# A change to a kernel

A Trainium2 kernel in raw Bass. Each change is traced through the code before it is run; then its result is given, and at the end why.

## The inputs

From the reference program:

~~~python
D_MODEL = 1024
BATCH = 1
SEQ = 1024
DEPTH = 1
CHUNK = 64
D_MIX = D_MODEL
POOL_WIDTH = D_MIX // 2
POOL_WINDOWS = (2, 4, 8, 16)
POOL_GROUPS = len(POOL_WINDOWS)
POOL_CH = POOL_WIDTH // POOL_GROUPS
HEAD_DIM = 64
N_Q_HEADS = (D_MIX - POOL_WIDTH) // HEAD_DIM
N_KV_HEADS = 2
Q_PER_KV = N_Q_HEADS // N_KV_HEADS
WINDOW = 128
N_WIN_CHUNKS = WINDOW // CHUNK
D_FF = 4 * D_MODEL
Q_WIDTH = N_Q_HEADS * HEAD_DIM
KV_WIDTH = N_KV_HEADS * HEAD_DIM
IN_WIDTH = POOL_WIDTH + Q_WIDTH + 2 * KV_WIDTH
NORM_EPS = 1e-6
MASK_VALUE = -1e30
kernel_name = "hybrid_pool_swa_sink_alibi_trunk"
_drawn_inputs = setup_inputs
def setup_inputs(seed: int = 0) -> dict:
    key = jax.random.key(seed)
    ks = jax.random.split(key, 12)
    f32 = jnp.float32
    x = jax.random.normal(ks[0], (BATCH, SEQ, D_MODEL), f32)
    norm1_g = 1.0 + 0.05 * jax.random.normal(ks[1], (DEPTH, D_MODEL), f32)
    w_in = jax.random.normal(ks[2], (DEPTH, D_MODEL, IN_WIDTH), f32) * D_MODEL ** -0.5
    pool_w = jax.random.normal(ks[3], (DEPTH, POOL_GROUPS, POOL_CH, POOL_CH), f32) * POOL_CH ** -0.5
    pool_scale = 1.0 + 0.1 * jax.random.normal(ks[4], (DEPTH, POOL_WIDTH), f32)
    q_norm_g = 1.0 + 0.05 * jax.random.normal(ks[5], (DEPTH, HEAD_DIM), f32)
    k_norm_g = 1.0 + 0.05 * jax.random.normal(ks[6], (DEPTH, HEAD_DIM), f32)
    sinks = 0.5 * jax.random.normal(ks[7], (DEPTH, N_Q_HEADS), f32)
    w_out = jax.random.normal(ks[8], (DEPTH, D_MIX, D_MODEL), f32) * D_MIX ** -0.5
    norm2_g = 1.0 + 0.05 * jax.random.normal(ks[9], (DEPTH, D_MODEL), f32)
    w_up = jax.random.normal(ks[10], (DEPTH, D_MODEL, D_FF), f32) * D_MODEL ** -0.5
    w_down = jax.random.normal(ks[11], (DEPTH, D_FF, D_MODEL), f32) * D_FF ** -0.5
    return {"x": x, "norm1_g": norm1_g, "w_in": w_in, "pool_w": pool_w,
            "pool_scale": pool_scale, "q_norm_g": q_norm_g, "k_norm_g": k_norm_g,
            "sinks": sinks, "w_out": w_out, "norm2_g": norm2_g,
            "w_up": w_up, "w_down": w_down}
def setup_inputs(seed=0):
    import zlib
    import numpy as np
    out = dict(_drawn_inputs(seed))
    spreads = {}
    factors = {'q_norm_g': 7.525, 'k_norm_g': 7.373, 'sinks': 8.0}
    for name, (base, spread) in spreads.items():
        noise = np.random.default_rng([zlib.crc32(name.encode()), seed]).standard_normal(out[name].shape)
        drawn = base * np.exp(spread * noise) if base else spread * noise
        out[name] = __import__('jax').numpy.asarray(drawn.astype(out[name].dtype))
    for name, factor in factors.items():
        out[name] = (out[name] * factor).astype(out[name].dtype)
    return out
~~~

## The kernel

This version passes the check below. Parts that the changes do not touch are left out, as marked.

~~~python
import concourse.bass as bass
from concourse import mybir
from contextlib import ExitStack
F32 = mybir.dt.float32
F32R = mybir.dt.float32r
BF16 = mybir.dt.bfloat16
ALU = mybir.AluOpType
ACT = mybir.ActivationFunctionType
AX = mybir.AxisListType
P = 128
BANK = 512
HI, LO = 0, 1
def hybrid_trunk(nc, x, x_T, columns, w_in, pool_w, w_out, norm2_g, w_up, w_down, out):
    SEQ, D = x.shape[1], x.shape[2]
    IN_W = w_in.shape[2]
    GROUPS = pool_w.shape[1]
    POOL_W = GROUPS * P
    HD = 64
    NQ = (IN_W - POOL_W - 2 * P) // HD
    D_FF = w_up.shape[2]
    CHUNK = HD
    Q_W = NQ * HD
    KT = D // P
    NT = SEQ // P
    NCH = 2 * NT
    PAIRS = NQ // 2
    WINDOWS = [2 << g for g in range(GROUPS)]
    HALO = WINDOWS[-1]
    EPS = 1e-6
    MASK = -1e30
    NF = D_FF // P
    NCK = NF // 2
    HALF = SEQ // 2
    KH = KT // 2
    ORDER = [h * KH + m for m in range(KH) for h in range(2)]
    assert KT == 8 and NT == 8 and PAIRS == 4 and IN_W == POOL_W + Q_W + 2 * P and D == 2 * BANK
    x_t = x[0].rearrange("(t p) d -> t p d", p=P)
    out_t = out[0].rearrange("(t p) d -> t p d", p=P)
# ... lines 39 to 42 left out
    x1_keep = nc.dram_tensor("x1_keep", [NT, P, D], F32, kind="Internal").ap()
    h_keep = nc.dram_tensor("h_keep", [7, NCK, P, HALF], F32, kind="Internal").ap()
    with ExitStack() as ctx:
        def sem(name):
            return ctx.enter_context(nc.semaphore(name))
        base = nc.sbuf_base + -nc.sbuf_base % 64
        def place(name, kb, shape, dtype):
            t = nc.alloc_sbuf_tensor_at(name, shape, dtype, offset=base + kb * 1024)
            return t[tuple(slice(None) for _ in shape)]
        X_AT = {(0, 1): 0, (0, 0): 16, (1, 0): 32, (1, 1): 48}
        xs = {q: place(f"xs{q[0]}{q[1]}", kb, [P, 2, KH, HALF], F32R) for q, kb in X_AT.items()}
        def act(part, kh, t, parts=slice(0, P)):
            return xs[kh, t // KH][parts, part, :, (t % KH) * P:(t % KH + 1) * P]
        def act_f(part, kh, t, parts=slice(0, P)):
            return act(part, kh, t, parts).bitcast(F32)
        WGT = 2 * KT * IN_W
# ... lines 59 to 61 left out
        FREE = 16320
        mem = place("mem", 144, [P, FREE], F32)
        at = [0]
        def take(words):
            a = at[0]
            at[0] += words
            assert at[0] <= FREE
            return a
        def view(a, words):
            return mem[:, a:a + words]
        KV_W = 2 * P
        UB = HALO + P
# ... lines 74 to 103 left out
        W_OUT_SLOT = [0, 1, 2, 3, 4, 0, 1, 4]
        dist = view(a_ws, P)
        resid = ([view(a_x + i * D, D) for i in range(2)] + [view(a_A + i * D, D) for i in range(2)]
                 + [view(a_B + i * D, D) for i in range(4)])
# ... lines 108 to 110 left out
        cols = small(KT + GROUPS + 2 + PAIRS)
# ... lines 112 to 115 left out
        NH = NQ + 2
# ... lines 117 to 135 left out
        s_op = [place(f"s_op{i}", kb, [P, 2, 2, HALF], F32R) for i, kb in enumerate((16, 0, 136))]
        b_op = [place(f"b_op{i}", kb, [P, 2, 2, BANK], F32R) for i, kb in enumerate((24, 8, 128))]
        b_sum = [place(f"b_sum{i}", kb, [P, 2, BANK], F32) for i, kb in enumerate((184, 188))]
        bank = [ctx.enter_context(nc.psum_tensor(f"bank{i}", [P, BANK], F32)) for i in range(8)]
        KV_B, Q_B, U_B = 2, 3, 4
        XT_B = [[5, 6], [1, 7]]
        UT_B, QT_B, KT_B = 0, 1, 7
        MIX_B, SC_B, OUT_B = 0, [5, 6], 7
        TOK_B = [2, 3, 4, 0]
# ... lines 145 to 150 left out
        stored = sem("stored")
# ... lines 152 to 172 left out
        mix_done, mix_hi, mix_lo = sem("mix_done"), sem("mix_hi"), sem("mix_lo")
        scores_done, biased, max_ready, negmax_ready, gap_ready = (sem(n) for n in (
            "scores_done", "biased", "max_ready", "negmax_ready", "gap_ready"))
        exp_done, denom_ready, inv_ready, probs_ready = (sem(n) for n in (
            "exp_done", "denom_ready", "inv_ready", "probs_ready"))
        pT_done, pT_copied, pv_done, att_hi, att_lo = (sem(n) for n in (
            "pT_done", "pT_copied", "pv_done", "att_hi", "att_lo"))
        tok_done, tok_added = sem("tok_done"), sem("tok_added")
        w_hi, w_lo = sem("w_hi"), sem("w_lo")
        w_diff_ready, w_one_ready, w_two_ready, w_four_ready = (sem(n) for n in (
            "w_diff_ready", "w_one_ready", "w_two_ready", "w_four_ready"))
        b12_kept, t_step, t_hi, t_lo = sem("b12_kept"), sem("t_step"), sem("t_hi"), sem("t_lo")
        up_done, act_read, dve_read = sem("up_done"), sem("act_read"), sem("dve_read")
        relu_done, h_ready, h_sum = sem("relu_done"), sem("h_ready"), sem("h_sum")
        op_hi, op_lo, b_summed = sem("op_hi"), sem("op_lo"), sem("b_summed")
        dn_group, dn_done, dn_evac = sem("dn_group"), sem("dn_done"), sem("dn_evac")
        KV_COLS, Q_COLS, U_COLS = slice(POOL_W + Q_W, IN_W), slice(POOL_W, POOL_W + Q_W), slice(0, POOL_W)
        PIECES = {0: (KV_COLS, Q_COLS, U_COLS), 1: (slice(POOL_W, IN_W), U_COLS)}
        def w_pieces(k):
            return PIECES.get(k, (slice(0, IN_W),))
        def w_count(k, cols=U_COLS):
            done = sum(len(w_pieces(j)) for j in range(k))
            return done + 1 + min(i for i, c in enumerate(w_pieces(k)) if c.start <= cols.start and cols.stop <= c.stop)
        NTOK = 2 * NT
        FIRST_XT = [(0, 0), (0, 1), (1, 0), (1, 1)]
        UP = ("M1", "M7", "M6", "M4", "M5", "M2", "M3")
        X_OP = {"M1": xs[0, 0], "M2": xs[1, 0], "M3": xs[1, 1], "M7": xs[0, 1], **t_op}
        SEQ = ([(c, m) for c in range(2) for m in ("M1", "M2")] + [(c, "M7") for c in range(2)]
               + [(0, "M6"), (0, "M4"), (0, "M5"), (1, "M6"), (0, "M3"), (1, "M4"), (1, "M5"), (2, "M1"), (1, "M3")]
               + [(c, m) for c in range(2, NCK) for m in UP if (c, m) != (2, "M1")])
        N_UP = len(SEQ)
        PQR = ((3, 5, 2), (0, 6, 4))
        A22, E, A11, C, DD, SA, SB, A12, A21 = range(9)
        def h_row(c, h):
            return h_set[c % 2][:, h, :] if h < 7 else h_mid[:, h - 7, :]
        def done_at(c, m):
            return SEQ.index((c, m)) + 1
        def act_at(c, m):
            return sum(1 for d in SEQ[:done_at(c, m)] if d[1] in ("M1", "M7", "M6", "M3"))
        def xt_bank(T, i):
            return bank[XT_B[T % 2][i]]
        def xT_count(T, i):
            return FIRST_XT.index((T, i)) + 1 if T < 2 else 2 * T + i + 1
        def weight_block(n):
            c, m = SEQ[n]
            r = raw[c % 2]
            return {"M1": r[:, 0:KH, 0:P], "M6": r[:, 0:KH, 0:P], "M2": r[:, KH:KT, 0:P], "M3": r[:, KH:KT, 0:P],
                    "M5": r[:, 0:KH, P:2 * P], "M4": r[:, KH:KT, P:2 * P], "M7": w_diff[c % 2]}[m]
        DOWN = ((SA, "B11", None, None, ((1, 0, ALU.add), (1, 1, ALU.subtract))),
                (SB, "B11", "B12", ALU.add, ((1, 1, ALU.add),)),
                (A11, "B12", "B22", ALU.subtract, ((0, 1, ALU.add), (1, 1, ALU.add))),
                (C, "B22", None, None, ((0, 0, ALU.subtract), (0, 1, ALU.add))),
                (DD, "B11", "B22", ALU.add, ((0, 0, ALU.add), (1, 1, ALU.add))),
                (A22, "B21", "B11", ALU.subtract, ((0, 0, ALU.add), (1, 0, ALU.add))),
                (E, "B21", "B22", ALU.add, ((0, 0, ALU.add),)))
        SUMMED = [p for p in range(7) if DOWN[p][2]]
        NG = NCK // 2
        DOWN_BANK = ((3, 5, 2, 1), (0, 6, 4, 7))
        def group_rows(q, g):
            return d_raw[q][:, 2 * g:2 * g + 2, :]
        def tile(t):
            return slice(t * P, (t + 1) * P)
        block = ctx.enter_context(nc.Block())
        @block.sync
        def _(sp):
            def load_xT(t):
                if t >= 2:
                    sp.wait_ge(xT_lo, xT_count(t - 2, 1))
                sp.dma_start(xT_slot[t % 2], x_T[t]).then_inc(xT_in[t % 2], 16)
            def load_x(t):
                if t >= 1:
                    sp.wait_ge(sumsq_ready, t)
                sp.dma_start(x_tok, x_t[t]).then_inc(x_tok_in, 16)
            def load_w_in(k):
                if k >= 6:
                    sp.wait_ge(w_in_lo, w_count(k - 6))
                sp.dma_start(w_in_stage[k % 6], w_in_k[k]).then_inc(w_in_in[k % 6], 16)
            def load_w_out(k):
                slot = W_OUT_SLOT[k]
                if slot in W_OUT_SLOT[:k]:
                    sp.wait_ge(rows_lo, W_OUT_SLOT.index(slot) + 1)
                dst, done = w_out_stage[slot], w_out_in[slot]
                if k < KT // 2:
                    sp.dma_start(dst, w_out_k[k]).then_inc(done, 16)
                else:
                    for s in range(2):
                        r = POOL_W + (s * PAIRS + k - KT // 2) * HD
                        sp.dma_start(dst[s * HD:(s + 1) * HD, :], w_out[0, r:r + HD, :]).then_inc(done, 16)
            def load_raw(c):
                sp.dma_start(raw[c % 2], w_up_k[:, :, c * 2 * P:(c + 1) * 2 * P]).then_inc(raw_in[c % 2], 16)
            def keep_x1(t):
                sp.wait_ge(tok_added, 2 * t + 2)
                sp.dma_start(x1_keep[ORDER[t]], resid[t]).then_inc(x1_kept[t // 2], 16)
            def keep_h(c):
                sp.wait_ge(h_sum, 5 * c + 3)
                sp.dma_start(h_keep[0:5, c].rearrange("i p n -> p i n"), h_set[c % 2][:, 0:5, :]).then_inc(h_first_kept[c % 2], 16)
                sp.wait_ge(h_sum, 5 * c + 5)
                sp.dma_start(h_keep[5:7, c].rearrange("i p n -> p i n"), h_set[c % 2][:, 5:7, :]).then_inc(h_rest_kept[c % 2], 16)
# ... lines 271 to 284 left out
            def load_d(q, g):
                i, k = int(q[1]) - 1, int(q[2]) - 1
                js = slice(2 * g, 2 * g + 2)
                sp.dma_start(d_raw[q][:, js, :], w_down_i[i][:, js, k * BANK:(k + 1) * BANK]).then_inc(d_in[q][g], 16)
            def bring_x1(t):
                sp.dma_start(resid[t], x1_keep[t]).then_inc(x1_back[t // KH], 16)
            def store_out(i, k):
                for st in range(KH):
                    t = KH * i + st
                    sp.dma_start(out_t[t][:, k * BANK:(k + 1) * BANK],
                                 resid[t][:, k * BANK:(k + 1) * BANK]).then_inc(stored, 16)
            load_xT(0)
            for k in range(6):
# ... lines 298 to 321 left out
            for t in range(2):
                sp.dma_start(resid[t], x_t[ORDER[t]]).then_inc(resid_in[t], 16)
            sp.wait_ge(uT_done, NT)
            sp.wait_ge(kT_done, NT)
            sp.wait_ge(values_ready, NT)
            for t in range(2, 4):
                sp.dma_start(resid[t], x_t[ORDER[t]]).then_inc(resid_in[t], 16)
            sp.wait_ge(mix_done, NT)
            sp.wait_ge(scores_done, 2 * NT)
            sp.wait_ge(biased, 2 * NT)
            sp.dma_start(norm2_row, norm2_g.to_broadcast([P, D])).then_inc(norm2_in, 16)
            for t in range(4, NT):
                sp.dma_start(resid[t], x_t[ORDER[t]]).then_inc(resid_in[t], 16)
            sp.wait_ge(pv_done, NT)
            load_raw(0)
# ... lines 337 to 358 left out
            for G in range(5, 7 * NG):
# ... lines 360 to 365 left out
                if G == 5:
                    for i in range(2):
                        sp.wait_ge(h_rest_kept[i], 16 * NCK // 2)
                        sp.wait_ge(h_first_kept[i], 16 * NCK // 2)
                    for m in range(KH):
                        sp.wait_ge(x1_kept[m], 32)
                if 5 <= G < 9:
                    bring_x1(KH + G - 5)
                if 10 <= G < 18:
                    load_d("B22", G - 10)
                if 15 <= G < 19:
                    bring_x1(G - 15)
                if 26 <= G < 34:
                    sp.wait_ge(b_summed, 2 * NG)
                    load_d("B21", G - 26)
                if G == 4 * NG + 6:
                    sp.wait_ge(dn_evac, 4 * 4)
                    store_out(0, 1)
                if G == 5 * NG + 6:
                    sp.wait_ge(dn_evac, 5 * 4)
                    store_out(1, 1)
                if G == 6 * NG + 6:
                    sp.wait_ge(dn_evac, 6 * 4)
                    store_out(1, 0)
            for st in range(KH):
                sp.wait_ge(dn_evac, 6 * 4 + st + 1)
                sp.dma_start(out_t[st][:, 0:BANK], resid[st][:, 0:BANK]).then_inc(stored, 16)
            sp.wait_ge(stored, 16 * NTOK)
        @block.gpsimd
        def _(pool):
            nc.gpsimd.memset(ident, 0.0).then_inc(setup_pool, 1)
            nc.gpsimd.memset(minus_half, -0.5).then_inc(setup_pool, 1)
            pool.wait_ge(setup_pool, 2)
            nc.gpsimd.affine_select(out=ident, in_=ident, compare_op=ALU.not_equal, fill=1.0, base=0,
                                    pattern=[[-1, P]], channel_multiplier=1).then_inc(setup_pool, 1)
            for s in range(2):
                pool.wait_ge(setup_pool, 3 + s)
                nc.gpsimd.iota(dist[s * HD:(s + 1) * HD, :], [[-1, P]], base=CHUNK, channel_multiplier=1,
                               allow_small_or_imprecise_dtypes=True).then_inc(setup_pool, 1)
            pool.wait_ge(setup_pool, 5)
            nc.gpsimd.iota(edge, [[0, GROUPS], [1, HALO]], base=1, channel_multiplier=0,
                           allow_small_or_imprecise_dtypes=True).then_inc(setup_pool, 1)
            pool.wait_ge(setup_pool, 6)
            def inverse_rms(T):
                pool.wait_ge(sumsq_ready, T + 1)
                nc.gpsimd.tensor_scalar(out=var[:, T:T + 1], in0=ssq[:, T:T + 1], scalar1=1.0 / D, scalar2=EPS,
                                        op0=ALU.mult, op1=ALU.add).then_inc(var_ready, 1)
                pool.wait_ge(var_ready, T + 1)
                nc.gpsimd.tensor_tensor(out=rinv[:, T:T + 1], in0=var[:, T:T + 1], in1=minus_half[:, 0:1],
                                        op=ALU.pow).then_inc(rinv_ready, 1)
            def window_sums(t):
# ... lines 417 to 423 left out
                for n, (dst, d0, src, s0, g0, shift) in enumerate(sums):
# ... lines 425 to 427 left out
                    nc.gpsimd.tensor_tensor(out=dst[:, d0:d0 + cnt, lo:UB], in0=src[:, s0:s0 + cnt, lo:UB],
                                            in1=src[:, s0:s0 + cnt, lo - shift:UB - shift],
                                            op=ALU.add).then_inc(win_step, 1)
            def head_squares(t):
                pool.wait_ge(q_copied, t + 1)
                pool.wait_ge(kv_copied, t + 1)
                qk = qkv[:, 0:Q_W + P]
                nc.gpsimd.tensor_tensor(out=squares, in0=qk, in1=qk, op=ALU.mult).then_inc(squares_ready, 1)
            def head_inverse_rms(t):
                pool.wait_ge(h_ssq_ready, t + 1)
                nc.gpsimd.tensor_scalar(out=h_var, in0=h_ssq, scalar1=1.0 / HD, scalar2=EPS,
                                        op0=ALU.mult, op1=ALU.add).then_inc(h_var_ready, 1)
                pool.wait_ge(h_var_ready, t + 1)
                nc.gpsimd.tensor_tensor(out=h_rinv, in0=h_var, in1=minus_half, op=ALU.pow).then_inc(h_rinv_ready, 1)
            def weight_sums(c, first=True, last=True):
                r = raw[c % 2]
                w11, w12, w21, w22 = (r[:, k:k + KH, f:f + P] for f in (0, P) for k in (0, KH))
                if first:
# ... lines 446 to 449 left out
                    pool.wait_ge(w_diff_ready, c + 1)
                    nc.gpsimd.tensor_tensor(out=w21, in0=w21, in1=w22, op=ALU.add).then_inc(w_one_ready, 1)
                if last:
                    pool.wait_ge(w_one_ready, c + 1)
# ... lines 454 to 479 left out
            def down_sum(G):
                p, g = divmod(G, NG)
                _, qa, qb, op, _ = DOWN[p]
                pool.wait_ge(d_in[qa][g], 16)
                pool.wait_ge(d_in[qb][g], 16)
                if G == SUMMED[0] * NG:
                    for i in range(2):
                        pool.wait_ge(h_first_kept[i], 16 * NCK // 2)
                pool.wait_ge(op_lo, 2 * (G - 1))
                nc.gpsimd.tensor_tensor(out=b_sum[G % 2], in0=group_rows(qa, g), in1=group_rows(qb, g),
                                        op=op).then_inc(b_summed, 1)
# ... lines 491 to 496 left out
        def _(sc):
            def sum_squares(T, src):
                if T >= 1:
                    sc.wait_ge(sumsq_ready, T)
                nc.scalar.activation(junk, src, ACT.Square, accum_out=ssq[:, T:T + 1]).then_inc(sumsq_ready, 1)
            def sum_squares_x(t):
                sc.wait_ge(x_tok_in, 16 * (t + 1))
                sum_squares(t, x_tok)
            def sum_squares_x1(t):
                sc.wait_ge(tok_added, 2 * t + 2)
                sum_squares(NT + t, resid[t])
            def x_high(t, halves=range(2)):
                for i in halves:
                    sc.wait_ge(xT_in[t % 2], 16 * (t // 2 + 1))
                    nc.scalar.activation(act(HI, i, t), xT_slot[t % 2][:, KH * i:KH * i + KH, :], ACT.Copy).then_inc(xT_hi, 1)
            def xT_high(T):
                t = ORDER[T - NT]
# ... lines 514 to 528 left out
            def split_w_in(k, pieces):
                for i in pieces:
                    cols = w_pieces(k)[i]
                    sc.wait_ge(w_in_in[k % 6], 16 * (k // 6 + 1))
                    nc.scalar.activation(w_in_s[:, k, HI, cols], w_in_stage[k % 6][:, cols], ACT.Copy,
                                         scale=g1[:, k:k + 1]).then_inc(w_in_hi, 1)
            def split_w_out(k):
                sc.wait_ge(in_done, KT * (NT - 1) + (2 * D * (k + 1) - 1) // (2 * IN_W) + 1)
                sc.wait_ge(w_out_in[W_OUT_SLOT[k]], w_out_count(k))
                nc.scalar.activation(w_out_s[:, k, HI, :], w_out_stage[W_OUT_SLOT[k]], ACT.Copy).then_inc(rows_hi, 1)
            def w_out_count(k):
                return sum(16 if j < KT // 2 else 32 for j in range(k + 1) if W_OUT_SLOT[j] == W_OUT_SLOT[k])
            def copy_kv(t):
                if t >= 1:
                    sc.wait_ge(values_ready, t)
                    sc.wait_ge(uT_done, t)
                    sc.wait_ge(kT_done, t)
                sc.wait_ge(kv_done, t + 1)
                sc.wait_ge(rinv_ready, t + 1)
                nc.scalar.activation(qkv[:, Q_W:Q_W + KV_W], bank[KV_B][:, 0:KV_W], ACT.Copy,
                                     scale=rinv[:, t:t + 1]).then_inc(kv_copied, 1)
            def copy_q(t):
                sc.wait_ge(q_done, t + 1)
                nc.scalar.activation(qkv[:, 0:Q_W].rearrange("p (t s d) -> p s t d", s=2, t=PAIRS),
                                     bank[Q_B][:, :].rearrange("p (s t d) -> p s t d", s=2, t=PAIRS),
                                     ACT.Copy, scale=rinv[:, t:t + 1]).then_inc(q_copied, 1)
            def copy_u(t):
                sc.wait_ge(in_done, KT * (t + 1))
                nc.scalar.activation(u_tok, bank[U_B][:, :], ACT.Copy, scale=rinv[:, t:t + 1]).then_inc(u_copied, 1)
            def evac_u(t):
                if t == 0:
                    sc.wait_ge(pads_ready, 2)
                sc.wait_ge(uT_done, t + 1)
                if t >= 1:
                    sc.wait_ge(pooled_ready, t)
                    sc.wait_ge(u_T_ready, t)
                    nc.scalar.activation(u_T[:, :, 0:HALO], u_T[:, :, P:P + HALO], ACT.Copy).then_inc(halo_ready, 1)
                    sc.wait_ge(halo_ready, t)
                nc.scalar.activation(u_T[:, :, HALO:UB], bank[UT_B][:, :].rearrange("p (g n) -> p g n", g=GROUPS),
                                     ACT.Copy).then_inc(u_T_ready, 1)
            def evac_qk(t):
                if t == 0:
                    sc.wait_ge(setup_done, 4)
                sc.wait_ge(qT_done, t + 1)
                nc.scalar.activation(q_T, bank[QT_B][:, :].rearrange("p (t c i) -> p c t i", t=PAIRS, c=2), ACT.Copy,
                                     scale=q_gain).then_inc(q_T_ready, 1)
                sc.wait_ge(kT_done, t + 1)
                nc.scalar.activation(keys_T[:, CHUNK + t * P:CHUNK + (t + 1) * P], bank[KT_B][:, 0:P], ACT.Copy,
                                     scale=k_gain).then_inc(keys_ready, 1)
            def evac_probs(t):
                for s in range(2):
                    sc.wait_ge(pT_done, 2 * t + s + 1)
                    if t >= 1:
                        sc.wait_ge(pv_done, t)
                    nc.scalar.activation(probs_T[s], bank[SC_B[s]][:, :], ACT.Copy).then_inc(pT_copied, 1)
            def mix_high(t):
                sc.wait_ge(mix_done, t + 1)
                for g in range(GROUPS):
                    nc.scalar.activation(act(HI, 0, t)[:, g, :], bank[MIX_B][:, g * P:(g + 1) * P], ACT.Copy,
                                         scale=pool_sc[:, g:g + 1]).then_inc(mix_hi, 1)
            def attention_high(t):
                sc.wait_ge(pv_done, t + 1)
                src = bank[OUT_B][:, :].rearrange("p (c t i) -> p t c i", c=2, t=PAIRS)
                nc.scalar.activation(act(HI, 1, t).rearrange("p t (c i) -> p t c i", c=2), src, ACT.Copy).then_inc(att_hi, 1)
            def exponentials(t, kv_heads=(0, 1)):
                for s in kv_heads:
                    n = 2 * t + s
                    sc.wait_ge(negmax_ready, n + 1)
                    for b in range(4):
                        nc.scalar.activation(scores[s][:, b, :], scores[s][:, b, :], ACT.Exp,
                                             bias=neg_max[s][:, b:b + 1],
                                             accum_out=row_sum[s][:, b:b + 1]).then_inc(exp_done, 1)
                    sc.wait_ge(gap_ready, n + 1)
                    nc.scalar.activation(sink_exp[s], sink_gap[s], ACT.Exp).then_inc(exp_done, 1)
# ... lines 603 to 615 left out
            def split_t(m):
                sc.wait_ge(t_step, 4 * KH)
                src = t_pair[:, :, ("M5", "M6", "M4").index(m)].rearrange("p m k n -> p k m n")
                nc.scalar.activation(t_op[m][:, HI].rearrange("p k (m n) -> p k m n", n=P), src, ACT.Copy).then_inc(t_hi, 1)
            def square(c, h):
                nc.scalar.activation(h_row(c, h), h_row(c, h), ACT.Square).then_inc(h_ready, 1)
            def keep_part(c, m):
                src, dst, freed = {"M1": (PQR[c % 2][0], u_one, 3), "M7": (PQR[c % 2][1], u_seven, 2),
                                   "M6": (PQR[c % 2][0], u_two, 1)}[m]
                sc.wait_ge(up_done, done_at(c, m))
                if c >= 2:
                    sc.wait_ge(dve_read, 3 * (c - 2) + freed)
                if m == "M1" and c == 0:
                    sc.wait_ge(rows_lo, KT)
                if m == "M6" and c == 0:
                    sc.wait_ge(xT_done, 2 * NT)
                nc.scalar.activation(dst[c % 2], bank[src][:, :], ACT.Copy).then_inc(act_read, 1)
            def added_z(c, i):
                h = (A12, A22, A11)[i]
                sc.wait_ge(dve_read, 3 * c + i + 1)
                nc.scalar.activation(h_row(c, h), h_row(c, h), ACT.Relu).then_inc(relu_done, 1)
                sc.wait_ge(relu_done, 3 * c + i + 1)
                square(c, h)
            def chained_z(c):
                sc.wait_ge(up_done, done_at(c, "M3"))
                sc.wait_ge(h_sum, 5 * c)
                nc.scalar.activation(h_row(c, A21), bank[PQR[c % 2][0]][:, :], ACT.Relu).then_inc(act_read, 1)
                sc.wait_ge(act_read, act_at(c, "M3"))
                square(c, A21)
            def split_operands(G):
                p, g = divmod(G, NG)
                if G < 3:
                    sc.wait_ge(up_done, done_at(NCK - 1, ("M1", "M7", "M5")[G]))
                    if G == 2:
                        sc.wait_ge(w_lo, N_UP)
                elif (G - 2) % NG == 0:
                    sc.wait_ge(dn_done, 4 * ((G - 2) // NG))
                else:
                    sc.wait_ge(dn_group, (G - 3) // NG * (NG - 1) + (G - 3) % NG + 1)
                sc.wait_ge(s_in_landed[G % 3], 16 * (G // 3 + 1))
                nc.scalar.activation(s_op[G % 3][:, HI], s_in[G % 3], ACT.Copy).then_inc(op_hi, 1)
                if p in SUMMED:
                    sc.wait_ge(b_summed, SUMMED.index(p) * NG + g + 1)
                    src = b_sum[G % 2]
                else:
                    sc.wait_ge(d_in[DOWN[p][1]][g], 16)
                    src = group_rows(DOWN[p][1], g)
                nc.scalar.activation(b_op[G % 3][:, HI], src, ACT.Copy).then_inc(op_hi, 1)
            sc.dma_start(cols, columns).then_inc(cols_in, 16)
            x_high(0, (0,))
            sc.wait_ge(cols_in, 16)
# ... lines 667 to 724 left out
            for n in range(N_UP):
# ... lines 726 to 733 left out
                    keep_part(c, m)
                elif m == "M4":
                    added_z(c, 0)
                elif m == "M5":
                    added_z(c, 1)
                    if c < 2:
                        added_z(c, 2)
                elif m == "M2" and c >= 2:
                    added_z(c, 2)
                elif m == "M3":
                    chained_z(c)
                if c == NCK - 1 and m in ("M5", "M2"):
                    split_operands(("M5", "M2").index(m))
            for G in range(2, 7 * NG):
                split_operands(G)
        @block.vector
        def _(dve):
            def x_low(t, halves=range(2)):
                for i in halves:
                    dve.wait_ge(xT_hi, xT_count(t, i))
                    nc.vector.tensor_tensor(out=act(LO, i, t), in0=xT_slot[t % 2][:, KH * i:KH * i + KH, :],
                                            in1=act_f(HI, i, t), op=ALU.subtract).then_inc(xT_lo, 1)
            def xT_low(T):
                t = ORDER[T - NT]
                paired = T % 2 == 1
                for i in ((1,) if paired else range(2)):
                    dve.wait_ge(xT_hi, 2 * T + (1 if paired else i + 1))
                    src = xt_bank(T, i)[:, :].rearrange("p (k n) -> p k n", k=4)
                    nc.vector.tensor_tensor(out=act(LO, i, t), in0=src, in1=act_f(HI, i, t),
                                            op=ALU.subtract).then_inc(xT_lo, 1)
                if paired:
                    dve.wait_ge(xT_hi, 2 * T + 2)
                    nc.vector.tensor_tensor(out=act(LO, 0, t), in0=t_pair[:, (T - NT) // 2, 3], in1=act_f(HI, 0, t),
                                            op=ALU.subtract).then_inc(xT_lo, 1)
            def x_combine(m):
                T = NT + 2 * m + 1
# ... lines 770 to 778 left out
                nc.vector.tensor_tensor(out=t1, in0=t1, in1=b11, op=ALU.subtract).then_inc(t_step, 1)
                nc.vector.tensor_tensor(out=t2, in0=b11, in1=t3, op=ALU.add).then_inc(t_step, 1)
                dve.wait_ge(t_step, 4 * m + 3)
                nc.vector.tensor_tensor(out=t4, in0=b21, in1=t2, op=ALU.subtract).then_inc(t_step, 1)
            def normed_x1(t):
                T = NT + t
                dve.wait_ge(rinv_ready, T + 1)
                dve.wait_ge(xT_done, 2 * t)
                dve.wait_ge(tok_added, 2 * t + 2)
                if t == 0:
                    dve.wait_ge(norm2_in, 16)
                nc.vector.scalar_tensor_tensor(out=x_norm, in0=resid[t], scalar=rinv[:, T:T + 1], in1=norm2_row,
                                               op0=ALU.mult, op1=ALU.mult).then_inc(x_norm_ready, 1)
            def split_w_in(k, pieces):
                for i in pieces:
                    cols = w_pieces(k)[i]
                    dve.wait_ge(w_in_hi, w_count(k, cols))
                    nc.vector.scalar_tensor_tensor(out=w_in_s[:, k, LO, cols], in0=w_in_stage[k % 6][:, cols],
                                                   scalar=g1[:, k:k + 1], in1=w_in_s[:, k, HI, cols].bitcast(F32),
                                                   op0=ALU.mult, op1=ALU.subtract).then_inc(w_in_lo, 1)
            def split_w_out(k):
                dve.wait_ge(rows_hi, k + 1)
                nc.vector.tensor_tensor(out=w_out_s[:, k, LO, :], in0=w_out_stage[W_OUT_SLOT[k]],
                                        in1=w_out_s[:, k, HI, :].bitcast(F32), op=ALU.subtract).then_inc(rows_lo, 1)
# ... lines 803 to 815 left out
            def place_values(t):
                dve.wait_ge(kv_copied, t + 1)
                v = qkv[:, Q_W + P:Q_W + KV_W]
                nc.vector.tensor_copy(values[:, t % 4, 1, :], v)
                nc.vector.tensor_copy(values[HD:P, t % 4, 0, :], v[0:HD, :])
                nc.vector.tensor_copy(values[0:HD, (t + 1) % 4, 0, :], v[HD:P, :]).then_inc(values_ready, 1)
            def head_sums(t):
                dve.wait_ge(squares_ready, t + 1)
                nc.vector.reduce_sum(h_ssq, squares.rearrange("p (h d) -> p h d", d=HD), axis=AX.X).then_inc(h_ssq_ready, 1)
            def head_norm(t):
                dve.wait_ge(h_rinv_ready, t + 1)
                qk = qkv[:, 0:Q_W + P].rearrange("p (h d) -> p h d", d=HD)
                scale = h_rinv.rearrange("p (h a) -> p h a", a=1).to_broadcast([P, NH, HD])
                nc.vector.tensor_tensor(out=qk, in0=qk, in1=scale, op=ALU.mult).then_inc(qk_ready, 1)
            def softmax_head(t, kv_heads=(0, 1)):
                for s in kv_heads:
# ... lines 832 to 836 left out
                    if t == 0:
                        nc.vector.tensor_tensor(out=dst[:, 0, :, CHUNK:], in0=src[:, 0, :, CHUNK:], in1=slopes[:, :, CHUNK:],
                                                op=ALU.add)
                        nc.vector.tensor_tensor(out=dst[:, 1, :, :], in0=src[:, 1, :, :], in1=slopes,
                                                op=ALU.add).then_inc(biased, 1)
                    else:
                        both = slopes.rearrange("p (c t) j -> p c t j", c=1).to_broadcast([P, 2, 2, P])
                        nc.vector.tensor_tensor(out=dst, in0=src, in1=both, op=ALU.add).then_inc(biased, 1)
                    dve.wait_ge(biased, n + 1)
                    nc.vector.reduce_max(smax[s], scores[s], axis=AX.X).then_inc(max_ready, 1)
# ... lines 847 to 852 left out
            def softmax_tail(t):
                for s in range(2):
                    n = 2 * t + s
                    dve.wait_ge(exp_done, 5 * (n + 1))
                    nc.vector.tensor_tensor(out=denom[s], in0=row_sum[s], in1=sink_exp[s],
                                            op=ALU.add).then_inc(denom_ready, 1)
                    dve.wait_ge(denom_ready, n + 1)
                    nc.vector.reciprocal(inv_den[s], denom[s]).then_inc(inv_ready, 1)
# ... lines 861 to 865 left out
            def mix_low(t):
                dve.wait_ge(mix_hi, GROUPS * (t + 1))
                for g in range(GROUPS):
                    nc.vector.scalar_tensor_tensor(out=act(LO, 0, t)[:, g, :], in0=bank[MIX_B][:, g * P:(g + 1) * P],
                                                   scalar=pool_sc[:, g:g + 1], in1=act_f(HI, 0, t)[:, g, :],
                                                   op0=ALU.mult, op1=ALU.subtract).then_inc(mix_lo, 1)
            def attention_low(t):
                dve.wait_ge(att_hi, t + 1)
                src = bank[OUT_B][:, :].rearrange("p (c t i) -> p t c i", c=2, t=PAIRS)
                hi, lo = (part.rearrange("p t (c i) -> p t c i", c=2) for part in (act_f(HI, 1, t), act(LO, 1, t)))
                nc.vector.tensor_tensor(out=lo, in0=src, in1=hi, op=ALU.subtract).then_inc(att_lo, 1)
            def add_out(G, bank_of_out, t, dh):
                dve.wait_ge(tok_done, G + 1)
                dst = resid[t][:, dh * BANK:(dh + 1) * BANK]
                nc.vector.tensor_tensor(out=dst, in0=bank_of_out[:, :], in1=dst, op=ALU.add).then_inc(tok_added, 1)
            def add_x1(t):
                dve.wait_ge(resid_in[t], 16)
                for dh in range(2):
                    add_out(2 * t + dh, bank[TOK_B[(2 * t + dh) % 4]], t, dh)
            def w_low(n):
                dve.wait_ge(w_hi, n + 1)
                nc.vector.tensor_tensor(out=ring[n % 6][:, LO], in0=weight_block(n), in1=ring[n % 6][:, HI].bitcast(F32),
                                        op=ALU.subtract).then_inc(w_lo, 1)
            def t_low(m):
                dve.wait_ge(t_hi, ("M6", "M4", "M5").index(m) + 1)
                src = t_pair[:, :, ("M5", "M6", "M4").index(m)].rearrange("p m k n -> p k m n")
                hi, lo = (t_op[m][:, part].rearrange("p k (m n) -> p k m n", n=P) for part in (HI, LO))
                nc.vector.tensor_tensor(out=lo, in0=src, in1=hi.bitcast(F32), op=ALU.subtract).then_inc(t_lo, 1)
            def add_z(c, i):
# ... lines 895 to 904 left out
                nc.vector.tensor_tensor(out=h_row(c, h), in0=bank[src][:, :], in1=kept[c % 2],
                                        op=ALU.add).then_inc(dve_read, 1)
            def h_add(c, out, a, b, op, squares_at):
                dve.wait_ge(h_ready, 4 * c + squares_at)
                if out in (E, C, DD):
                    if c >= 2:
                        dve.wait_ge(h_first_kept[c % 2], 16 * (c // 2))
                elif c >= 2:
                    dve.wait_ge(h_rest_kept[c % 2], 16 * (c // 2))
                nc.vector.tensor_tensor(out=h_row(c, out), in0=h_row(c, a), in1=h_row(c, b),
                                        op=op).then_inc(h_sum, 1)
            def operands_low(G):
                p, g = divmod(G, NG)
                dve.wait_ge(op_hi, 2 * G + 1)
                nc.vector.tensor_tensor(out=s_op[G % 3][:, LO], in0=s_in[G % 3], in1=s_op[G % 3][:, HI].bitcast(F32),
                                        op=ALU.subtract).then_inc(op_lo, 1)
                src = b_sum[G % 2] if p in SUMMED else group_rows(DOWN[p][1], g)
                dve.wait_ge(op_hi, 2 * G + 2)
                nc.vector.tensor_tensor(out=b_op[G % 3][:, LO], in0=src, in1=b_op[G % 3][:, HI].bitcast(F32),
                                        op=ALU.subtract).then_inc(op_lo, 1)
            def add_product(p, st):
                dve.wait_ge(dn_done, 4 * p + st + 1)
                outs = DOWN[p][4]
                for n, (i, k, op) in enumerate(outs):
                    dst = resid[KH * i + st][:, k * BANK:(k + 1) * BANK]
                    ins = nc.vector.tensor_tensor(out=dst, in0=dst, in1=bank[DOWN_BANK[p % 2][st]][:, :], op=op)
                    if n == len(outs) - 1:
                        ins.then_inc(dn_evac, 1)
            dve.wait_ge(setup_pool, 6)
            steps = [0]
            def step(ins):
                steps[0] += 1
                ins.then_inc(setup_dve, 1)
                dve.wait_ge(setup_dve, steps[0])
# ... lines 939 to 945 left out
            def window_edges():
                for g, w in enumerate(WINDOWS):
                    step(nc.vector.tensor_scalar(out=edge[:, g, :], in0=edge[:, g, :], scalar1=float(w), scalar2=None,
                                                 op0=ALU.min))
                step(nc.vector.reciprocal(edge, edge))
                for g, w in enumerate(WINDOWS):
                    step(nc.vector.tensor_scalar(out=edge[:, g, :], in0=edge[:, g, :], scalar1=float(w), scalar2=None,
                                                 op0=ALU.mult))
# ... lines 954 to 1033 left out
            for n in range(N_UP):
# ... lines 1035 to 1049 left out
                elif m == "M5":
                    add_z(c, 1)
                    if c < 2:
                        add_z(c, 2)
                elif m == "M2" and c >= 2:
                    add_z(c, 2)
                if m in ("M4", "M5", "M2") and n + 5 < N_UP:
                    w_low(n + 5)
                ended = 0 if (c, m) == (1, "M6") else 1 if (c, m) == (2, "M1") else c if m == "M3" and c >= 2 else None
                if ended is not None:
                    h_add(ended, E, A12, A22, ALU.subtract, 2)
                    h_add(ended, C, A11, A12, ALU.add, 3)
                    h_add(ended, DD, A11, A22, ALU.add, 3)
                if (c, m) == (0, "M3"):
                    h_add(c, SA, A21, A22, ALU.add, 4)
                    h_add(c, SB, A21, A11, ALU.subtract, 4)
                if c == NCK - 1 and m in ("M5", "M2"):
                    operands_low(("M5", "M2").index(m))
            h_add(NCK - 1, SA, A21, A22, ALU.add, 4)
            h_add(NCK - 1, SB, A21, A11, ALU.subtract, 4)
            for G in range(2, 7 * NG):
                operands_low(G)
                p, g = divmod(G - 2, NG)
                if p >= 1 and g < 4:
                    if p in (1, 3) and g == 0:
                        dve.wait_ge(x1_back[1 if p == 1 else 0], 16 * KH)
                    add_product(p - 1, g)
            for st in range(4):
                add_product(6, st)
        @block.tensor
        def _(pe):
            def passes(out_ap, lhs, rhs, first, last, chained=False):
                nc.tensor.matmul(out_ap, lhs[HI], rhs[HI], start=first, stop=False, skip_group_check=chained)
                nc.tensor.matmul(out_ap, lhs[HI], rhs[LO], start=False, stop=False, skip_group_check=chained)
                return nc.tensor.matmul(out_ap, lhs[LO], rhs[HI], start=False, stop=last, skip_group_check=chained)
            def transpose_x(T):
                pe.wait_ge(x_norm_ready, T - NT + 1)
                pe.wait_ge(xT_lo, 2 * T)
                if T == NT + 1:
                    pe.wait_ge(att_lo, NT)
                if T >= NT + 2:
                    pe.wait_ge(t_step, 4 * ((T - NT) // 2))
                for i in range(2):
                    for k in range(4):
                        last = nc.tensor.transpose(xt_bank(T, i)[:, k * P:(k + 1) * P],
                                                   x_norm[:, (4 * i + k) * P:(4 * i + k + 1) * P], ident)
                    last.then_inc(xT_done, 1)
            def project_in(t, ks):
                lhs = lambda k: [act(part, k // KH, t)[:, k % KH, :] for part in (HI, LO)]
                rhs = lambda k, a, n: [w_in_s[:, k, part, a:a + n] for part in (HI, LO)]
                for k in ks:
                    if k in (0, KT // 2):
                        pe.wait_ge(xT_lo, xT_count(t, k // KH))
                    if t == 0:
                        pe.wait_ge(w_in_lo, w_count(k, KV_COLS))
                    first, stop = k == 0, k == KT - 1
                    if k == 0 and t >= 1:
                        pe.wait_ge(kv_copied, t)
                    last = passes(bank[KV_B][:, 0:KV_W], lhs(k), rhs(k, POOL_W + Q_W, KV_W), first, stop)
# ... lines 1109 to 1161 left out
            def transpose_probs(t):
                for c in range(2):
                    pe.wait_ge(probs_ready, PAIRS * (2 * t + c + 1))
                    for pr in range(PAIRS):
                        last = nc.tensor.transpose(bank[SC_B[c]][:, pr * P:(pr + 1) * P], scores[c][:, pr, :], ident)
                    last.then_inc(pT_done, 1)
            def mix(t):
                pe.wait_ge(pooled_ready, t + 1)
                pe.wait_ge(u_T_ready, t + 1)
                if t == 0:
                    pe.wait_ge(pool_map_in, 16)
                windows = [win_a[:, 0, :], win_b[:, 0, :], win_a[:, 2, :], win_b[:, 2, :]]
                for g in range(GROUPS):
                    last = nc.tensor.matmul(bank[MIX_B][:, g * P:(g + 1) * P], pool_map[:, g, :],
                                            windows[g][:, HALO:UB], start=True, stop=True)
                last.then_inc(mix_done, 1)
# ... lines 1178 to 1193 left out
            def attend(t):
                pe.wait_ge(values_ready, t + 1)
                if t + 1 < NT:
                    pe.wait_ge(keys_ready, t + 2)
                pe.wait_ge(pT_copied, 2 * t + 2)
                for c in range(2):
                    cols = slice(c * 2 * P, (c + 1) * 2 * P)
                    for s in range(2):
                        half = slice(s * HD, (s + 1) * HD)
                        last = nc.tensor.matmul(bank[OUT_B][half, cols], values[:, t % 4, c, half], probs_T[s][:, cols],
                                                start=True, stop=True)
                last.then_inc(pv_done, 1)
# ... lines 1206 to 1242 left out
            def up(n):
# ... lines 1244 to 1247 left out
                if c < 2:
# ... lines 1249 to 1252 left out
                    elif m == "M7":
                        pe.wait_ge(t_step, 4 * KH)
                if c == 0:
                    pe.wait_ge(xT_lo, 4 * NT - 2 if m in ("M1", "M2") else 4 * NT)
                    if m in t_op:
                        pe.wait_ge(t_lo, ("M6", "M4", "M5").index(m) + 1)
                if m == "M1" and c >= 2:
                    pe.wait_ge(act_read, act_at(c - 2, "M3"))
                elif m == "M7" and c >= 2:
                    pe.wait_ge(dve_read, 3 * (c - 2) + 1)
                elif m == "M2" and c >= 2:
                    pe.wait_ge(dve_read, 3 * (c - 2) + 3)
                elif m == "M3":
                    pe.wait_ge(dve_read, 3 * c + 2)
                elif m in ("M6", "M4", "M5"):
                    pe.wait_ge(act_read, act_at(c, {"M6": "M1", "M4": "M7", "M5": "M6"}[m]))
                pe.wait_ge(w_lo, n + 1)
                for k in range(KH):
                    last = passes(out[:, :], [ring[n % 6][:, part, k, :] for part in (HI, LO)],
                                  [X_OP[m][:, part, k, :] for part in (HI, LO)],
                                  first and k == 0, k == KH - 1, chained=not first)
                last.then_inc(up_done, 1)
            def down(p, g):
                G = p * NG + g
                pe.wait_ge(op_lo, 2 * G + 2)
                tiles = [(j, st) for j in range(2) for st in range(4)]
                if p == 6 and g == NG - 1:
                    tiles = [(j, st) for st in range(4) for j in range(2)]
                for j, st in tiles:
                    if g == 0 and j == 0 and p >= 2:
                        pe.wait_ge(dn_evac, 4 * (p - 2) + st + 1)
                    if G in (0, NG) and j == 0 and st == 0:
                        pe.wait_ge(dve_read, 3 * (NCK if G else NCK - 1))
                        pe.wait_ge(act_read, 4 * (NCK if G else NCK - 1))
                    last = passes(bank[DOWN_BANK[p % 2][st]][:, :],
                                  [s_op[G % 3][:, part, j, st * P:(st + 1) * P] for part in (HI, LO)],
                                  [b_op[G % 3][:, part, j, :] for part in (HI, LO)],
                                  g == 0 and j == 0, g == NG - 1 and j == 1)
                    if g == NG - 1 and j == 1:
                        last.then_inc(dn_done, 1)
                if g < NG - 1:
                    last.then_inc(dn_group, 1)
            for n in range(N_UP):
                up(n)
                if n == 1:
                    transpose_x(2 * NT - 1)
            for p in range(7):
                for g in range(NG):
                    down(p, g)
_INS = ["x", "x_T", "columns", "w_in", "pool_w", "w_out", "norm2_g", "w_up", "w_down"]
def kernel(**inputs):
    import numpy as np
    import concourse.bacc as bacc
    from concourse.bass_utils import run_bass_kernel_spmd
    nc = bacc.Bacc("TRN2", target_bir_lowering=False, num_devices=1)
    x = np.asarray(inputs["x"])
    twice = lambda a: np.tile(np.asarray(a)[0], 2)[:, None]
# ... lines 1310 to 1313 left out
    laid["columns"] = np.concatenate(
        [np.asarray(inputs["norm1_g"]).reshape(-1, P).T, np.asarray(inputs["pool_scale"]).reshape(-1, P).T,
         twice(inputs["q_norm_g"]), twice(inputs["k_norm_g"]),
         np.concatenate([np.tile(sinks[i::2], (P // 2, 1)) for i in range(2)])], axis=1)
    arrays, args = {}, []
    for name in _INS:
        a = np.ascontiguousarray(laid[name])
        arrays[f"in_{name}"] = a
        args.append(nc.dram_tensor(f"in_{name}", a.shape, mybir.dt.from_np(a.dtype), kind="ExternalInput").ap())
    shape = arrays["in_x"].shape
    args.append(nc.dram_tensor("out_x", shape, F32, kind="ExternalOutput").ap())
# ... lines 1325 to 1328 left out
~~~

## The check

Each version is built for the chip and then run in the instruction-level simulator with its race detector on. The run must end, and the outputs must be finite and agree with the reference within bounds. A version can fail by a data race, a semaphore race, a deadlock, NaN or inf, wrong values, a read of memory that it has not written, or a refusal by the build. The simulator fills memory that was never written with NaN and refuses most reads of bytes that still belong to an earlier tile.

## Change 1, to the kernel above

~~~diff
--- before.py
+++ after.py
@@ -185,6 +185,7 @@
         up_done, act_read, dve_read = sem("up_done"), sem("act_read"), sem("dve_read")
         relu_done, h_ready, h_sum = sem("relu_done"), sem("h_ready"), sem("h_sum")
         op_hi, op_lo, b_summed = sem("op_hi"), sem("op_lo"), sem("b_summed")
+        last_added = sem("last_added")
         dn_group, dn_done, dn_evac = sem("dn_group"), sem("dn_done"), sem("dn_evac")
         KV_COLS, Q_COLS, U_COLS = slice(POOL_W + Q_W, IN_W), slice(POOL_W, POOL_W + Q_W), slice(0, POOL_W)
         PIECES = {0: (KV_COLS, Q_COLS, U_COLS), 1: (slice(POOL_W, IN_W), U_COLS)}
@@ -227,6 +228,7 @@
                 (E, "B21", "B22", ALU.add, ((0, 0, ALU.add),)))
         SUMMED = [p for p in range(7) if DOWN[p][2]]
         NG = NCK // 2
+        LAST_CUT, LAST_BANK = BANK // 2, (0, 6)
         DOWN_BANK = ((3, 5, 2, 1), (0, 6, 4, 7))
         def group_rows(q, g):
             return d_raw[q][:, 2 * g:2 * g + 2, :]
@@ -389,8 +391,9 @@
                     store_out(1, 0)
             for st in range(KH):
                 sp.wait_ge(dn_evac, 6 * 4 + st + 1)
-                sp.dma_start(out_t[st][:, 0:BANK], resid[st][:, 0:BANK]).then_inc(stored, 16)
-            sp.wait_ge(stored, 16 * NTOK)
+                cols = slice(0, LAST_CUT if st == KH - 1 else BANK)
+                sp.dma_start(out_t[st][:, cols], resid[st][:, cols]).then_inc(stored, 16)
+            sp.wait_ge(stored, 16 * (NTOK + 1))
         @block.gpsimd
         def _(pool):
             nc.gpsimd.memset(ident, 0.0).then_inc(setup_pool, 1)
@@ -746,6 +749,8 @@
                     split_operands(("M5", "M2").index(m))
             for G in range(2, 7 * NG):
                 split_operands(G)
+            sc.wait_ge(dn_evac, 7 * 4 + 1)
+            sc.dma_start(out_t[KH - 1][:, LAST_CUT:BANK], resid[KH - 1][:, LAST_CUT:BANK]).then_inc(stored, 16)
         @block.vector
         def _(dve):
             def x_low(t, halves=range(2)):
@@ -1074,8 +1079,17 @@
                     if p in (1, 3) and g == 0:
                         dve.wait_ge(x1_back[1 if p == 1 else 0], 16 * KH)
                     add_product(p - 1, g)
-            for st in range(4):
+            first_half, second_half = slice(0, LAST_CUT), slice(LAST_CUT, BANK)
+            dve.wait_ge(dn_group, 7 * (NG - 1))
+            nc.vector.tensor_tensor(out=resid[3][:, 0:BANK], in0=resid[3][:, 0:BANK], in1=bank[DOWN_BANK[0][3]][:, :],
+                                    op=ALU.add).then_inc(last_added, 1)
+            for st in range(3):
                 add_product(6, st)
+            dve.wait_ge(last_added, 1)
+            for i, cols in enumerate((first_half, second_half)):
+                dve.wait_ge(dn_done, 6 * 4 + 4 + i)
+                nc.vector.tensor_tensor(out=resid[3][:, cols], in0=resid[3][:, cols], in1=bank[LAST_BANK[i]][:, cols],
+                                        op=ALU.add).then_inc(dn_evac, 1)
         @block.tensor
         def _(pe):
             def passes(out_ap, lhs, rhs, first, last, chained=False):
@@ -1277,7 +1291,7 @@
                 pe.wait_ge(op_lo, 2 * G + 2)
                 tiles = [(j, st) for j in range(2) for st in range(4)]
                 if p == 6 and g == NG - 1:
-                    tiles = [(j, st) for st in range(4) for j in range(2)]
+                    tiles = [(j, st) for st in range(3) for j in range(2)]
                 for j, st in tiles:
                     if g == 0 and j == 0 and p >= 2:
                         pe.wait_ge(dn_evac, 4 * (p - 2) + st + 1)
@@ -1287,8 +1301,17 @@
                     last = passes(bank[DOWN_BANK[p % 2][st]][:, :],
                                   [s_op[G % 3][:, part, j, st * P:(st + 1) * P] for part in (HI, LO)],
                                   [b_op[G % 3][:, part, j, :] for part in (HI, LO)],
-                                  g == 0 and j == 0, g == NG - 1 and j == 1)
+                                  g == 0 and j == 0,
+                                  j == 1 and g == (NG - 2 if p == 6 and st == 3 else NG - 1))
                     if g == NG - 1 and j == 1:
+                        last.then_inc(dn_done, 1)
+                if p == 6 and g == NG - 1:
+                    for i, cols in enumerate((slice(0, LAST_CUT), slice(LAST_CUT, BANK))):
+                        pe.wait_ge(dn_evac, 4 * 5 + 1 + i)
+                        for j in range(2):
+                            last = passes(bank[LAST_BANK[i]][:, cols],
+                                          [s_op[G % 3][:, part, j, 3 * P:4 * P] for part in (HI, LO)],
+                                          [b_op[G % 3][:, part, j, cols] for part in (HI, LO)], j == 0, j == 1)
                         last.then_inc(dn_done, 1)
                 if g < NG - 1:
                     last.then_inc(dn_group, 1)
~~~

### Trace

1. Hunks in order.
- Declaration: new semaphore `last_added`.
- Constants: `LAST_CUT = 256`, `LAST_BANK = (0, 6)`.
- Sync: the final store of `resid[3]` is cut to columns 0:256 and the final wait becomes `16 * (NTOK + 1)`.
- Scalar: after its last `split_operands`, it waits for `dn_evac` 29 and stores columns 256:512 of `resid[3]`.
- Vector: the fourth `add_product(6, 3)` becomes a full-width add from bank 1 (`last_added`) and two half adds from banks 0 and 6 (`dn_evac`).
- Tensor: row tile 3 of p=6 stops accumulating in bank 1 at g=6. Its g=7 part goes to banks 0 and 6 in column halves, each half incrementing `dn_done`.

2. Constants. D_FF = 4096 gives NF = 32, NCK = 16, NG = 8. Products p = 0..6 have G = 0..55, KH = 4 and NTOK = 16. `DOWN_BANK[0] = (3, 5, 2, 1)` serves even p, so p=6 row tile 3 is bank 1. `DOWN_BANK[1] = (0, 6, 4, 7)` serves odd p, so banks 0 and 6 last held p=5 row tiles 0 and 1.

3. Do start and stop stay matched in bank 1? For p=6, st=3 the stop test is `j == 1 and g == (NG - 2 ...)`, hence g=6, j=1. Start is at g=0, j=0. At g=7, `tiles` has `range(3)`, so bank 1 is not touched again. For p<6, and for st 0..2 of p=6, the stop stays at g=7. The p=5 groups in banks 0 and 6 are therefore closed before the new ones open. Each new half has start on j=0 and stop on j=1 through `j == 0, j == 1`; inside `passes` only the first matmul starts and only the third stops. The Trainium skill's PSUM page says `first_mm` clears the written bits of the whole bank in the quadrants written; banks 0 and 6 hold one open group each, so nothing else loses its bits.

4. Are banks 0 and 6 free when rewritten? The code is `pe.wait_ge(dn_evac, 4 * 5 + 1 + i)`: 21, then 22. Products 0..4 give 20 increments; p=5 st=0 gives 21 (bank 0), st=1 gives 22 (bank 6). `A22` has two outputs, both reading the bank, and the increment sits on the last of them. Both reads are thus covered. These adds run in Vector iterations G=50 and 51, before `operands_low(55)`, so the wait cannot hold PE in a cycle.

5. `dn_done` counts. After p=5 it is 24. At p=6, g=7, tiles (j, st) run st 0, 1, 2 with j inner, giving 25, 26, 27. The retained `last.then_inc(dn_done, 1)` is at the indentation of the `for i` body, outside `for j`, so it fires once per half: 28, 29. Vector waits 25, 26, 27 in `add_product(6, st)` and `6 * 4 + 4 + i` = 28, 29 in the halves. All increments come from PE, whose matmuls complete in program order. They match.

6. `dn_group` counts. It gets one increment per g<7, so 7 per product. After p=6, g=6 it is 49, and the increment is on tile (j=1, st=3), the last writer of bank 1. Vector's `7 * (NG - 1)` = 49 is exactly that. Scalar's largest wait is at G=55: (52//8)·7 + 52%8 + 1 = 47, unchanged. Can Vector's wait for 49 hang? PE's `down(6, 6)` needs `op_lo` 110, from `operands_low(54)`, issued before the wait. There is no cycle.

7. Is the new full-width add ordered after p=5's write of the same bytes? `add_product(5, 3)` runs at iteration G=53 (G-2 = 51 = 6·8+3) and writes `resid[3][:, 0:512]` with no increment on that first output. The Vector page warns that same-engine read-after-write needs more than queue order. The chain: that write, then its second output, then `operands_low(54)` increments `op_lo` to 110; PE waits for 110 in `down(6, 6)`; PE increments `dn_group` to 49; Vector waits for 49. Vector is a strict FIFO, so the write has finished. Closed by `dve.wait_ge(dn_group, 7 * (NG - 1))`.

8. The half adds read what the full-width add wrote. `dve.wait_ge(last_added, 1)` comes before both and closes it. The halves touch disjoint columns 0:256 and 256:512, so they need no order between them.

9. Same bytes in bank and result? PE writes `bank[LAST_BANK[i]][:, cols]` with `b_op[..][:, part, j, cols]` and weights `3 * P:4 * P`; Vector reads `bank[LAST_BANK[i]][:, cols]` for the same slices. Bank 0 columns 0:256 and bank 6 columns 256:512 are written before being read; their other halves are not read. The sum is old + groups 0..6 + group 7, with the `ADD` of `E`'s only output (0, 0). Every add has one PSUM input, float32, which is legal.

10. Bank collisions at the end. Vector reads bank 1 while PE writes 3, 5, 2, then 0, 6. It reads bank 3 after 25, bank 5 after 26, bank 2 after 27, bank 0 after 28 while PE writes bank 6, and bank 6 after 29. No bank is shared by the two engines at once; Scalar has no PSUM access left here.

11. `dn_evac` and the stores. After p=5: 24; three add_products: 27; halves: 28, 29. The full-width add does not count here, as it uses `last_added`. Sync waits 25, 26, 27, 28; at 28, columns 0:256 of `resid[3]` are final, and it stores only these. Scalar waits 29 and stores 256:512. The concurrent Vector write to 256:512 does not overlap Sync's read. The destination slices in `out_t[3]` are disjoint too.

12. `stored` total. `store_out` three times is 12 DMAs, then 4 final ones, plus Scalar's one: 17. The wait is 16·17 = 272. It needs every increment, so two issuing queues sharing the semaphore cannot satisfy it early. Scalar's DMA never depends on Sync's last wait, so no hang follows.

13. Operand slots: PE's later reads of `s_op[55 % 3]` and `b_op` = slot 1 come after `op_lo` 112, and no split follows G=55. Nothing overwrites them.

14. Names. `cols` becomes local in the Sync and Vector bodies. Printed code there uses the outer `cols` nowhere directly; the nested helper `split_w_in` binds its own, and the columns load is in Scalar. In PE it is local to `down`. Some setup lines of Vector and Sync are left out and are not guessed at.

15. Weighing. No fault was found. The riskiest new access is the early read-modify-write of `resid[3][:, 0:BANK]` from bank 1, after an un-incremented write by the same engine; it is closed by the wait for `dn_group` 49 behind `op_lo` 110. The next riskiest, reuse of banks 0 and 6, is closed by the waits for 21 and 22. The forecast is that the version passes.

Verdict before the run: it passes the check (chance of passing: 92 in 100).

### Result

The version passed the check. It also gave the right result on a Trainium2 chip.

## Why change 1 passed

A near version failed with a data race:

~~~text
PsumBankConflict: PSUM bank conflict (core 0): DVE READ(bank1) and the earlier PE WRITE(bank1) both use PSUM bank 1, partitions 0-31, and nothing orders them: the earlier instruction is PE instruction #4006 and engine DVE is only synchronized with PE instructions through #4000.
Prior Instruction I-8779 :  PE Matmult out=[dt.float32@bank1_set+256:[[512, 128], [1, 256]]] in=[dt.float32r@b_op1_88_set+768:[[2048, 128], [1, 256]], dt.float32r@s_op1_85_set+1920:[[2048, 128], [1, 128]]] start_tensor_calc=False stop_tensor_calc=True tile_size=(128, 128) tile_position=(0, 0)  update:S[dn_done]++1
[cut]
~~~

From that version to this one (the hunks that bear on the fault; one other is left out):

~~~diff
--- before.py
+++ after.py
@@ -228,5 +229,5 @@
         SUMMED = [p for p in range(7) if DOWN[p][2]]
         NG = NCK // 2
-        LAST_CUT = BANK // 2
+        LAST_CUT, LAST_BANK = BANK // 2, (0, 6)
         DOWN_BANK = ((3, 5, 2, 1), (0, 6, 4, 7))
         def group_rows(q, g):
@@ -1079,10 +1080,15 @@
                         dve.wait_ge(x1_back[1 if p == 1 else 0], 16 * KH)
                     add_product(p - 1, g)
+            first_half, second_half = slice(0, LAST_CUT), slice(LAST_CUT, BANK)
+            dve.wait_ge(dn_group, 7 * (NG - 1))
+            nc.vector.tensor_tensor(out=resid[3][:, 0:BANK], in0=resid[3][:, 0:BANK], in1=bank[DOWN_BANK[0][3]][:, :],
+                                    op=ALU.add).then_inc(last_added, 1)
             for st in range(3):
                 add_product(6, st)
-            for i, cols in enumerate((slice(0, LAST_CUT), slice(LAST_CUT, BANK))):
+            dve.wait_ge(last_added, 1)
+            for i, cols in enumerate((first_half, second_half)):
                 dve.wait_ge(dn_done, 6 * 4 + 4 + i)
-                nc.vector.tensor_tensor(out=resid[3][:, cols], in0=resid[3][:, cols],
-                                        in1=bank[DOWN_BANK[0][3]][:, cols], op=ALU.add).then_inc(dn_evac, 1)
+                nc.vector.tensor_tensor(out=resid[3][:, cols], in0=resid[3][:, cols], in1=bank[LAST_BANK[i]][:, cols],
+                                        op=ALU.add).then_inc(dn_evac, 1)
         @block.tensor
         def _(pe):
@@ -1297,14 +1303,14 @@
                                   [b_op[G % 3][:, part, j, :] for part in (HI, LO)],
                                   g == 0 and j == 0,
-                                  j == 1 and (g == NG - 1 or p == 6 and g == NG - 2 and st == 3))
+                                  j == 1 and g == (NG - 2 if p == 6 and st == 3 else NG - 1))
                     if g == NG - 1 and j == 1:
                         last.then_inc(dn_done, 1)
                 if p == 6 and g == NG - 1:
-                    for cols in (slice(0, LAST_CUT), slice(LAST_CUT, BANK)):
+                    for i, cols in enumerate((slice(0, LAST_CUT), slice(LAST_CUT, BANK))):
+                        pe.wait_ge(dn_evac, 4 * 5 + 1 + i)
                         for j in range(2):
-                            last = passes(bank[DOWN_BANK[0][3]][:, cols],
+                            last = passes(bank[LAST_BANK[i]][:, cols],
                                           [s_op[G % 3][:, part, j, 3 * P:4 * P] for part in (HI, LO)],
-                                          [b_op[G % 3][:, part, j, cols] for part in (HI, LO)],
-                                          False, j == 1, chained=True)
+                                          [b_op[G % 3][:, part, j, cols] for part in (HI, LO)], j == 0, j == 1)
                         last.then_inc(dn_done, 1)
                 if g < NG - 1:
~~~

The easiest place to break was the end of product 6. Vector adds the first column half of row tile 3 while PE still computes the second. In the near version both halves went to `bank[DOWN_BANK[0][3]]`, bank 1. Vector's wait for `dn_done` 28 covered only PE's first six matmuls of the tail, through #4000. The six of the second half, ending at #4006 with output at `bank1_set+256`, were unordered against Vector's read of bank 1. Disjoint columns do not help: the PSUM page says two engines collide on one bank and quadrant, whatever the columns, and the message applies the same rule.

Here `bank[LAST_BANK[i]][:, cols]` sends the halves to banks 0 and 6. After `dn_done` 28 Vector reads bank 0 while PE may write only bank 6. Bank 1 keeps groups 0 to 6, its last write precedes `dn_group` 49, and Vector waits with `dve.wait_ge(dn_group, 7 * (NG - 1))` before reading it.

Reusing banks 0 and 6 is safe because of `pe.wait_ge(dn_evac, 4 * 5 + 1 + i)`: counts 21 and 22 follow the reads of product 5's row tiles 0 and 1. Each half starts its own group with `j == 0`, so no stale sum enters. `last_added` orders the half adds after the full-width add.

The trace in hindsight. The forecast was right. Step 10 decided it, by listing which bank each engine touches after each count; steps 3, 4 and 6 supplied the groups and the waits behind it. Recounted: `dn_evac` 21 and 22, `dn_group` 49, `op_lo` 110, `dn_done` 28 and 29, and 17 stores for a wait of 272. Step 14 left open whether unprinted lines of the Sync and Vector bodies use the outer `cols`, which the new assignments make local there; the successful build and run settle that doubt.

To carry over. When a PSUM result is split into column halves so that one engine can read the first while TensorE writes the second, check that the halves lie in different banks, and that each reused bank waits for its last reader.
